# A change to a kernel

A Trainium2 kernel in raw Bass. Each change is traced through the code before it is run; then its result is given, and at the end why.

## The inputs

From the reference program:

~~~python
D_MODEL = 1024
BATCH = 1
SEQ = 256
DEPTH = 2
DEC_BATCH = 8
DEC_SEQ = 4
PAST_LEN = 1024
PAGE_SIZE = 128
HEAD_DIM = 64
N_HEADS = D_MODEL // HEAD_DIM
H_SB = N_HEADS // 2
H_MOBA = N_HEADS - H_SB
MOBA_BLOCK = 256
MOBA_TOPK = 3
NSA_HQ = N_HEADS
NSA_HKV = 4
NSA_GROUP = NSA_HQ // NSA_HKV
CMP_BLOCK = 32
CMP_STRIDE = 16
CMP_HIDDEN = 256
SLC_BLOCK = 64
SLC_TOPK = 16
WINDOW = 512
D_FF = ((8 * D_MODEL + 3 * 256 - 1) // (3 * 256)) * 256
ROPE_THETA = 10000.0
NORM_EPS = 1e-6
SB_QBLOCK = 128
GATHER_QBLOCK = 16
N_EVEN = (DEPTH + 1) // 2
N_ODD = DEPTH // 2
EVEN_IN = 3 * N_HEADS * HEAD_DIM
ODD_IN = NSA_HQ * HEAD_DIM + 6 * NSA_HKV * HEAD_DIM + 3 * NSA_HQ
NEG_BIG = -1e30
FORCE_SCORE = 1e9
kernel_name = 'hybrid_stickbreak_moba_nsa_step'
_drawn_inputs = setup_inputs
def setup_inputs(seed: int = 0) -> dict:
    key = jax.random.key(seed)
    ks = jax.random.split(key, 24)
    n_pages = PAST_LEN // PAGE_SIZE
    n_pool = (5 * DEC_BATCH * n_pages + 3) // 4
    win_eff = min(WINDOW, PAST_LEN)
    f32 = jnp.float32
    def nrm(k, shape, scale=1.0):
        return jax.random.normal(k, shape, f32) * scale
    def gain(k, shape):
        return 1.0 + 0.02 * jax.random.normal(k, shape, f32)
    page_table = jax.random.permutation(ks[0], n_pool)[:DEC_BATCH * n_pages].reshape(DEC_BATCH, n_pages).astype(jnp.int32)
    return {
        'x_prompt': nrm(ks[1], (BATCH, SEQ, D_MODEL)),
        'x_sample': nrm(ks[2], (DEC_BATCH, DEC_SEQ, D_MODEL)),
        'cache_kv0': nrm(ks[3], (N_EVEN, n_pool, PAGE_SIZE, 2, N_HEADS, HEAD_DIM)),
        'cache_kv1': nrm(ks[4], (N_ODD, n_pool, PAGE_SIZE, 4, NSA_HKV, HEAD_DIM)),
        'state_win': nrm(ks[5], (N_ODD, DEC_BATCH, win_eff, 2, NSA_HKV, HEAD_DIM)),
        'page_table': page_table,
        'g_mix0': gain(ks[6], (N_EVEN, D_MODEL)),
        'w_in0': nrm(ks[7], (N_EVEN, D_MODEL, EVEN_IN), D_MODEL ** -0.5),
        'g_q0': gain(ks[8], (N_EVEN, HEAD_DIM)),
        'g_k0': gain(ks[9], (N_EVEN, HEAD_DIM)),
        'w_out0': nrm(ks[10], (N_EVEN, N_HEADS * HEAD_DIM, D_MODEL), (N_HEADS * HEAD_DIM) ** -0.5),
        'g_mix1': gain(ks[11], (N_ODD, D_MODEL)),
        'w_in1': nrm(ks[12], (N_ODD, D_MODEL, ODD_IN), D_MODEL ** -0.5),
        'g_q1': gain(ks[13], (N_ODD, HEAD_DIM)),
        'g_k1': gain(ks[14], (N_ODD, 3, HEAD_DIM)),
        'cmp_pe': nrm(ks[15], (N_ODD, 2, CMP_BLOCK, HEAD_DIM), 0.1),
        'cmp_w1': nrm(ks[16], (N_ODD, 2, CMP_BLOCK * HEAD_DIM, CMP_HIDDEN), (CMP_BLOCK * HEAD_DIM) ** -0.5),
        'cmp_w2': nrm(ks[17], (N_ODD, 2, CMP_HIDDEN, HEAD_DIM), CMP_HIDDEN ** -0.5),
        'w_out1': nrm(ks[18], (N_ODD, NSA_HQ * HEAD_DIM, D_MODEL), (NSA_HQ * HEAD_DIM) ** -0.5),
        'g_ffn': gain(ks[19], (DEPTH, D_MODEL)),
        'w_gu': nrm(ks[20], (DEPTH, D_MODEL, 2 * D_FF), D_MODEL ** -0.5),
        'w_down': nrm(ks[21], (DEPTH, D_FF, D_MODEL), D_FF ** -0.5),
    }
def setup_inputs(seed=0):
    import zlib
    import numpy as np
    out = dict(_drawn_inputs(seed))
    spreads = {}
    factors = {'g_mix0': 2.722,
     'g_q0': 8.0,
     'g_k0': 5.224,
     'g_mix1': 2.819,
     'g_q1': 8.0,
     'g_k1': 4.141,
     'g_ffn': 2.985,
     'cmp_pe': 4.449}
    for name, (base, spread) in spreads.items():
        noise = np.random.default_rng([zlib.crc32(name.encode()), seed]).standard_normal(out[name].shape)
        drawn = base * np.exp(spread * noise) if base else spread * noise
        out[name] = __import__('jax').numpy.asarray(drawn.astype(out[name].dtype))
    for name, factor in factors.items():
        out[name] = (out[name] * factor).astype(out[name].dtype)
    return out
~~~

## The kernel

This version passes the check below. Parts that the changes do not touch are left out, as marked.

~~~python
from contextlib import ExitStack
import concourse.bass as bass
from concourse import mybir
import numpy as np
F32 = mybir.dt.float32
I32 = mybir.dt.int32
ALU = mybir.AluOpType
ACT = mybir.ActivationFunctionType
AX = mybir.AxisListType.X
P = 128
D = 1024
KD = D // P
TP, NB, NQ = 256, 8, 4
# ... lines 14 to 17 left out
HD, NH, NKV = 64, 16, 4
# ... lines 19 to 26 left out
NCS = PAST // 16 - 1
NCP = TP // 16 - 1
CH = 256
# ... lines 30 to 38 left out
NG, XB, XW = NCS // 3, 5, 170
# ... lines 40 to 47 left out
def constants():
# ... lines 49 to 64 left out
    co, si = np.cos(ang).astype(np.float32), np.sin(ang).astype(np.float32)
# ... lines 66 to 90 left out
def trunk(nc, off, x_prompt, x_sample, cache_kv0, cache_kv1, state_win, page_table, w_in0, w_out0, w_in1, w_out1,
# ... lines 92 to 94 left out
    with ctx:
        def sb(name, cols, dt=F32, rows=P):
            return ctx.enter_context(nc.sbuf_tensor(name, [rows, cols], dt))
        def sem(name):
            return ctx.enter_context(nc.semaphore(name))
        hT = sb("hT", KD * T)[:].rearrange("p (k t) -> p k t", t=T)
        xT = sb("xT", KD * T)[:].rearrange("p (k t) -> p k t", t=T)
        oT = xT
        y_early = xT.rearrange("p k t -> p (k t)")[:, 0:2 * 512].rearrange("p (t n) -> p t n", t=2)
        ring_t = sb("ring", SLOTS * SLOTW)
        ring = ring_t[:].rearrange("p (s n) -> p s n", s=SLOTS)
        narrow = ring_t[:].rearrange("p (s n) -> p s n", n=NARROW)
        proj_t = sb("proj", 3 * N0)
        proj = proj_t[:].rearrange("p (t n) -> p t n", t=3)
# ... lines 109 to 114 stand in the diff
        big = sb("big", 2 * 8 * 512)
        KT = big[:].rearrange("p (b i n) -> p b i n", b=2, i=8)
        actT = big[:, 0:FT * T].rearrange("p (f t) -> p f t", t=T)
        XS = [big[:, i * 8 * XW:(i + 1) * 8 * XW].rearrange("p (o n) -> p o n", o=8) for i in range(XB)]
# ... lines 119 to 124 left out
        R = sb("rows", 4 * RW)[:].rearrange("p (r n) -> p r n", r=4)
        pq = sb("pq", 2944)
# ... lines 127 to 130 left out
        KR = [x.rearrange("p (h o n) -> p h o n", h=NKV, o=8)
# ... lines 132 to 137 left out
        tsum = [big[:, FT * T:FT * T + HK * HT], qT.rearrange("p k t -> p (k t)")[:, 0:HK * HT], pq[:, 0:HK * HT],
                proj_t[:, 3 * N0 - HK * HT:3 * N0]]
        tsum = [x.rearrange("p (k n) -> p k n", k=HK) for x in tsum]
        hidp = pq[:, 2304:2304 + 4 * 64].rearrange("p (j n) -> p j n", j=4)
# ... lines 142 to 148 stand in the diff
        gc = sb("gc", 4 * KD)
        gr = sb("gr", 6 * HD)
        pec = sb("pec", 32)
        cb = sb("cb", 4)
        rt = sb("rt", 3)
        rst = R[:, 3, 0:T]
        smp_t = sb("smp", 2 * P)
        smp = smp_t[:].rearrange("p (b n) -> p b n", b=2)
        pages = sb("pages", NB * NPG, I32, 1)
        ss = sb("ss", 3 * 28)[:].rearrange("p (t n) -> p t n", t=3)
        gates = sb("gates", 3 * 48)[:].rearrange("p (t n) -> p t n", t=3)
        gp = sb("gp", NH * 6)[:].rearrange("p (h n) -> p h n", h=NH)
        gs = sb("gs", 12)[:].rearrange("p (g n) -> p g n", g=4)
        st = sb("st", 96)
        osm = sb("osm", 2 * HD)[:].rearrange("p (b n) -> p b n", b=2)
        ps = [ctx.enter_context(nc.psum_tensor(f"ps{i}", [P, 512], F32)) for i in range(8)]
# ... lines 165 to 174 left out
        s_gain, s_io, s_const, s_kv, s_out, s_w1 = (sem(n) for n in ("s_gain", "s_io", "s_const", "s_kv", "s_out", "s_w1"))
# ... lines 176 to 191 left out
        a_e, a_w, a_t = [sem(f"pexp{i}") for i in L2], [sem(f"pweights{i}") for i in L2], [sem(f"pturned{i}") for i in L2]
        a_te, a_pv, a_oe = [sem(f"pkept{i}") for i in L2], [sem(f"pvdone{i}") for i in L2], [sem(f"pokept{i}") for i in L2]
# ... lines 194 to 198 left out
        r_w, r_t, r_te = [sem(f"dweights{i}") for i in L2], [sem(f"dturned{i}") for i in L2], [sem(f"dkept{i}") for i in L2]
# ... lines 200 to 203 left out
        c_b, c_x, c_h, c_he, c_w, c_we = (sem(n) for n in ("cmp_weights_summed", "cmp_data_summed", "cmp_hidden", "cmp_silu", "cmp_out", "cmp_kept"))
        c_a, c_y, s_w2 = sem("cmp_doubled"), sem("cmp_combined"), sem("cmp_last_weights")
        c_g = sem("cmp_second_data_summed")
        p_h, p_he, p_w, p_we = (sem(n) for n in ("pcmp_hidden", "pcmp_silu", "pcmp_out", "pcmp_kept"))
        m_s, m_m, m_e, m_w = (sem(n) for n in ("pcs_scores", "pcs_shifted", "pcs_exp", "pcs_weights"))
# ... lines 209 to 235 left out
        w1_h = cmp_w1[0].rearrange("k (i p) n -> p k i n", p=P)
# ... lines 237 to 377 left out
        def cmp_out(u, si, n):
            return ps[2 * (u % 2) + si // 2][:, (si % 2) * 169:(si % 2) * 169 + n]
# ... lines 380 to 386 left out
        def _(sp):
            n_first = off["group"][0]
            sp.dma_start(ct[:, 0:n_first], consts[:, 0:n_first]).then_inc(s_io, 16)
            for t in range(2):
                sp.dma_start(proj[:, t, 0:D], x_prompt[0, t * P:(t + 1) * P, :]).then_inc(s_io, 16)
            sp.dma_start(proj[0:TS, 2, 0:D], x_sample.rearrange("b q d -> (b q) d")).then_inc(s_io, 16)
            sp.dma_start(gc[:], gcol).then_inc(s_gain, 16)
            def late_constants():
# ... lines 395 to 398 left out
                sp.dma_start(w2[:, :, :, :], cmp_w2[0].rearrange("k (h p) n -> p k h n", p=P)).then_inc(s_const, 16)
            for name, _, _ in plan:
# ... lines 401 to 404 left out
                if kind == "w1r":
                    sp.wait_ge(t_p[0], 12)
                    sp.wait_ge(s_kv, 48)
                    for t in range(2):
                        sp.dma_start(proj[:, t, 0:8 * CH].rearrange("p (i n) -> p i n", n=CH),
                                     w1_h[:, 0, 8 * t:8 * t + 8, :]).then_inc(s_w1, 16)
# ... lines 411 to 456 left out
                for dst, src in jobs:
                    if isinstance(src, tuple):
                        c, b, pg, part = src
# ... lines 460 to 466 left out
            sp.dma_start(yp[0][:, 512:1024], proj[:, 0, 512:1024]).then_inc(s_io, 16)
            sp.wait_ge(y_d, 1)
            sp.dma_start(yp[1][:, 512:1024], proj[:, 1, 512:1024]).then_inc(s_io, 16)
            sp.wait_ge(y_e, 4)
            sp.wait_ge(y_d, 2)
            sp.dma_start(y_sample.rearrange("b q d -> (b q) d"), proj[0:TS, 2, 0:D]).then_inc(s_io, 16)
            sp.wait_ge(s_io, 64 + 16 * 5)
        @block.tensor
        def _(pe):
            mm = nc.tensor.matmul
# ... lines 477 to 492 left out
            def mean_cols(i):
                pe.wait_ge(n_ac, i + 1)
                mm(ps[7][:, 0:T], C("mean"), sqT[:, 0, :], start=True, stop=True).then_inc(n_ps, 1)
# ... lines 496 to 521 left out
            def turn_qk(l, which):
                for i in which:
# ... lines 524 to 535 left out
                    cols = [c + j * P for j in range(4)] if c is not None else [1536, 1664, 2048, 2176]
# ... lines 537 to 540 left out
            def prompt0():
                def scores(j):
# ... lines 543 to 551 left out
                    for e in range(2):
                        mm(s[e][:, P:3 * P], q[e][:, P:2 * P], k[e][:, 0:2 * P], start=True, stop=True).then_inc(a_s[0], 1)
                def turn_w(h):
                    pe.wait_ge(a_w[0], h + 1)
                    if h >= 2:
                        pe.wait_ge(a_te[0], h - 1)
                    for j in range(3):
                        last = turn(ps[2 + h % 2][:, j * P:(j + 1) * P], R[:, 3, (h % 2) * 384 + j * P:(h % 2) * 384 + (j + 1) * P])
                    last.then_inc(a_t[0], 1)
                def values(j):
                    pe.wait_ge(a_te[0], 2 * j + 2)
# ... lines 563 to 631 left out
            def turn_weights0(g, i):
                if i == 0:
                    pe.wait_ge(r_w[0], 2 * (g + 1))
# ... lines 635 to 643 left out
                last.then_inc(r_t[0], 1)
# ... lines 645 to 739 left out
            def second(kp):
                pe.wait_ge(c_he, 2 * kp + 2)
                if kp >= 1:
                    pe.wait_ge(c_we, kp)
                if backs_before[kp]:
                    pe.wait_ge(v_e[0], backs_before[kp])
                bank = ps[7 if kp < 7 else 0]
                for b2 in range(2):
                    if kp < 4:
                        for par in range(2):
                            for e in range(2):
                                for hf in range(2):
                                    a = b2 * 252 + (2 * e + par) * NCS
                                    last = mm(bank[par * 64:par * 64 + 64, b2 * P + e * NCS:b2 * P + (e + 1) * NCS], w2[:, 0, hf, :],
                                              hid[:, hf, a:a + NCS], start=hf == 0, stop=hf == 1)
                    else:
                        for h in range(NKV):
                            for hf in range(2):
                                a = b2 * 252 + h * NCS
                                last = mm(bank[0:NCS, b2 * KVW + h * HD:b2 * KVW + (h + 1) * HD], hid[:, hf, a:a + NCS], w2[:, 1, hf, :],
                                          start=hf == 0, stop=hf == 1)
                last.then_inc(c_w, 1)
# ... lines 762 to 776 left out
            def product(i, part):
                kp, hf, si, u = i // 8, i // 4 % 2, i % 4, i // 4
                s, n = PRODUCTS[si], 169 if kp % 4 == 0 else 168
                if part == 0:
                    if i == 0:
                        pe.wait_ge(r_ps[0], 5)
                        pe.wait_ge(r_sg, 5)
                        pe.wait_ge(s_w1, 32)
                    if i == 32:
                        pe.wait_ge(s_w1, 64)
                    if i == 36:
                        pe.wait_ge(s_w2, 32)
                    if i in (2, 3, 34, 35, 38, 39):
                        pe.wait_ge(c_b, 2 * (kp // 4 + hf * (kp == 4)) + si - 1)
                    if si == 0 and u >= 2:
                        pe.wait_ge(c_y, u - 1)
                    if hf == 0:
# ... lines 794 to 803 stand in the diff
                kv = j // 2
                q = [qT[64 * e:64 * e + 64, j, :] for e in range(2)]
                for br in range(2):
                    k = [kT[64 * e:64 * e + 64, 4 * br + kv, :] for e in range(2)]
                    for e in range(2):
                        mm(ps[2 * e + br][:, 0:P], q[e][:, 0:P], k[e][:, 0:P], start=True, stop=True)
                    for e in range(2):
                        last = mm(ps[2 * e + br][:, P:3 * P], q[e][:, P:2 * P], k[e][:, 0:2 * P], start=True, stop=True)
                        if br == 1:
                            last.then_inc(a_s[1], 1)
            def compress_prompt():
                NW = NKV * 16 - 1
# ... lines 816 to 822 left out
                def turn_hidden(k):
                    pe.wait_ge(p_he, 2 * k + 1)
                    for hf in range(2):
                        last = turn(ps[7 - k][:, hf * 64:hf * 64 + NW], hid_rows[0:NW, k, hf * P:(hf + 1) * P], NW)
# ... lines 827 to 832 left out
                products(1, 0, 4)
                turn_qk(1, (9,))
# ... lines 835 to 847 stand in the diff
                        last = mm(ps[4][0:NCP, h * HD:(h + 1) * HD], hidp[:, 2 + hf, h * 16:h * 16 + NCP], w2[:, 1, hf, :],
                                  start=hf == 0, stop=hf == 1)
                last.then_inc(p_w, 1)
# ... lines 851 to 875 stand in the diff
                    else:
                        pe.wait_ge(m_w, 1)
                    for j in range(4):
# ... lines 879 to 885 stand in the diff
                    pe.wait_ge(m_v, 3)
                    pe.wait_ge(m_k, 1 if j < 4 else 2)
                    o = [ps[7][64 * e:64 * e + 64, 0:TP] for e in range(2)]
                    X = [PTp[:, (2 * j + e) % 4, :] for e in range(2)]
                    for e in range(2):
                        r = 32 * ((2 * j + e) % 4)
                        mm(o[e], vcp[r:r + NCP, kv * HD:(kv + 1) * HD], XC[r:r + NCP, kv * 256:(kv + 1) * 256], start=True, stop=False)
                    for br in range(2):
                        v = NQ1 + (3 + 2 * br) * KVW + kv * HD
                        for e in range(2):
                            mm(o[e], proj[:, 0, v:v + HD], X[e][:, br * 384:br * 384 + 256], start=False, stop=False)
                        for e in range(2):
                            last = mm(o[e][:, P:2 * P], proj[:, 1, v:v + HD], X[e][:, br * 384 + 256:br * 384 + 384],
                                      start=False, stop=br == 1)
# ... lines 900 to 906 stand in the diff
                    if j >= 2:
                        values(j - 1)
                    if j == 2:
                        turn_compressed(1)
                    if j < NH // 2:
# ... lines 912 to 944 left out
            def importance(g):
# ... lines 946 to 948 left out
                mm(ps[4][:, 0:64], C("group"), R[:, 2, (g % 2) * 256:(g % 2) * 256 + 64], start=True, stop=True).then_inc(i_p, 1)
            def turn_weights1(g):
                if g < 3:
                    kept_k1(pe, 2 * g + 3, 5)
                pe.wait_ge(r_w[1], g + 1)
                for i in range(4):
# ... lines 955 to 967 left out
                    last.then_inc(r_t[1], 1)
# ... lines 969 to 1061 left out
        def _(act):
            f = nc.scalar.activation
            def copy(out, in_):
                return f(out, in_, ACT.Copy)
            for j in range(2):
                for t in range(3):
                    act.wait_ge(io_t, 3 * j + t + 1)
                    v = ps[2 * t + j][:, :].rearrange("p (i n) -> p i n", i=4)
                    copy(hT[:, 4 * j:4 * j + 4, t * P:t * P + WT[t]], v[:, :, 0:WT[t]]).then_inc(x_e, 1)
# ... lines 1071 to 1074 left out
            def project_in(l):
# ... lines 1076 to 1086 left out
                for i, n in enumerate(IN_ORDER[l]):
                    w = nin[l][n]
                    b = (i % 2) * 3
                    for t in range(2):
                        act.wait_ge(in_p[l], 3 * i + t + 1)
                        f(proj[:, t, n * 512:n * 512 + w], ps[b + t][:, 0:w], ACT.Copy, scale=rt[:, t:t + 1]).then_inc(in_e[l], 1)
# ... lines 1093 to 1099 left out
                    else:
                        f(proj[0:TS, 2, n * 512:n * 512 + w], ps[b + 2][0:TS, 0:w], ACT.Copy, scale=rt[0:TS, 2:3]).then_inc(in_e[l], 1)
# ... lines 1102 to 1130 left out
            def prompt0():
# ... lines 1132 to 1145 left out
                def keep(h):
                    act.wait_ge(a_t[0], h + 1)
                    if h >= 2:
                        act.wait_ge(a_pv[0], h - 1)
                    copy(PTp[:, h % 2, 0:384], ps[2 + h % 2][:, 0:384]).then_inc(a_te[0], 1)
                def keep_out(h):
                    if h % 2 == 1:
                        act.wait_ge(a_pv[0], h + 1)
                        copy(oT[:, h // 2, 0:TP], ps[4 + (h // 2) % 2][:, 0:TP]).then_inc(a_oe[0], 1)
# ... lines 1155 to 1162 left out
            def keep_k0(lo, hi):
                for cc in range(lo, hi):
                    for p in range(0, 8, 2):
# ... lines 1166 to 1169 left out
                        copy(KT[:, cc % 2, p, :], ps[5 + i % 3][:, :]).then_inc(k_a[0], 1)
                        if (cc, p // 2) in EARLY_TURNS:
                            keep_p0(0, EARLY_TURNS.index((cc, p // 2)))
            def sigmoids0(g):
                act.wait_ge(k_s[0], 64 * (g + 1))
                act.wait_ge(k_n[0], g + 1)
                if g:
                    act.wait_ge(r_t[0], 6 * g)
# ... lines 1178 to 1196 left out
            def keep_p0(g, i):
                y, c0 = i // 3, 4 * (i % 3)
                act.wait_ge(r_t[0], g * 6 + i + 1)
# ... lines 1200 to 1215 left out
            def keep_cmp(kp, g):
# ... lines 1217 to 1221 left out
                for par in range(2):
                    last = copy(KR[b2][par * 64:par * 64 + 64, 2 * i2, :, 32 * half:32 * half + 32],
                                x[:, :, :, par].rearrange("p n o -> p o n"))
                last.then_inc(k_a[1], 1)
            def double(u):
                n = 169 if u // 2 % 4 == 0 else 168
                act.wait_ge(c_h, 4 * (u + 1))
                if u >= 1:
                    act.wait_ge(c_y, u)
# ... lines 1231 to 1242 stand in the diff
                if kp >= 1:
                    act.wait_ge(c_w, kp)
                j = 2 * (kp // 4) + hf
                f(hid[:, hf, :], pq[:, 2048:2048 + 504], ACT.Silu, scale=0.5, bias=cb[:, j:j + 1]).then_inc(c_he, 1)
            def prompt1():
                def probs(h):
                    act.wait_ge(a_m[1], 2 * h + 2)
                    W, b = R[:, h % 3, :], 16 * (h % 3)
                    for j, (lo, hi) in enumerate(((0, 128), (128, 384), (384, 512), (512, 768))):
                        last = f(W[:, lo:hi], W[:, lo:hi], ACT.Exp, scale=SC, bias=st[:, b + 4 + j:b + 5 + j],
# ... lines 1253 to 1263 stand in the diff
                    f(Wc, Wc, ACT.Exp, scale=SC).then_inc(m_e, 1)
                def keep_compressed(half):
                    act.wait_ge(m_t, half + 1)
                    copy(XC[:, half * 512:(half + 1) * 512], ps[6][:, :]).then_inc(m_k, 1)
                def keep_out(h):
                    if h % 2 == 1:
                        act.wait_ge(a_pv[1], h + 1)
                        copy(oT[:, h // 2, 0:TP], ps[7][:, 0:TP]).then_inc(a_oe[1], 1)
                probs(0)
                for h in range(NH):
# ... lines 1274 to 1296 left out
            def keep_k1(b):
                for i in range(0, 6, 2 - b % 2):
# ... lines 1299 to 1301 left out
                    copy(KT[:, b % 2, i, :], ps[6 + i % 2][:, :]).then_inc(k_a[2], 1)
            def keep_p1(g):
                for i in range(4):
                    act.wait_ge(r_t[1], 4 * g + i + 1)
# ... lines 1306 to 1322 left out
            for step in steps:
# ... lines 1324 to 1329 left out
                elif step[0] == "product" and step[2] == 1:
                    u, si = step[1] // 4, step[1] % 4
# ... lines 1332 to 1339 stand in the diff
            squares(1, o_e[0])
            ffn(0)
            squares(2, d_e[0])
            project_in(1)
            for k in range(2):
                act.wait_ge(p_h, 2 * k + 1)
                copy(hid_rows[0:63, k, :], ps[PCMP_BANKS[k]][0:63, 0:CH]).then_inc(p_he, 1)
# ... lines 1347 to 1349 left out
                for hf in range(2):
                    j = 2 * k + hf
                    last = f(hidp[:, j, 0:63], ps[7 - k][:, hf * 64:hf * 64 + 63], ACT.Silu, bias=cb[:, j:j + 1])
                last.then_inc(p_he, 1)
# ... lines 1354 to 1372 left out
            for t in range(2):
                act.wait_ge(io_t, 7 + t)
                copy(y_early[:, t, :], ps[6 + t][:, :]).then_inc(y_e, 1)
            act.wait_ge(s_kv, 48 + 16 * 5 + 16 * NB)
            act.wait_ge(io_t, 9)
            copy(proj[:, 0, 512:1024], ps[0][:, :]).then_inc(y_e, 1)
            act.wait_ge(io_t, 11)
            copy(proj[0:TS, 2, 0:512], ps[2][0:TS, :]).then_inc(y_e, 1)
        @block.vector
        def _(dve):
            v = nc.vector
            chained = [0]
            def link(ins):
                chained[0] += 1
                ins.then_inc(ch, 1)
                dve.wait_ge(ch, chained[0])
# ... lines 1389 to 1407 left out
            def norm_rope(l):
                A, B = R[:, 0, 0:512], R[:, 1, 0:512]
                h0 = 0
                for gi, (n, c, H, g) in enumerate(ROPED[l]):
# ... lines 1412 to 1414 left out
                    for t in range(3):
                        w = WT[t]
                        X = proj[0:w, t, c:c + H * HD]
# ... lines 1418 to 1427 left out
                    for t in range(3):
                        w = WT[t]
                        X = proj[0:w, t, c:c + H * HD].rearrange("p (h d) -> p h d", h=H)
                        a = A[0:w, 0:H * HD].rearrange("p (h d) -> p h d", h=H)
                        b = B[0:w, 0:H * HD].rearrange("p (h d) -> p h d", h=H)
                        co, si = C("cos", t * HD, (t + 1) * HD, w), C("sin", t * HD, (t + 1) * HD, w)
# ... lines 1434 to 1438 left out
                        tt(X, a, b, ALU.add).then_inc(q_d[l], 1)
                        dve.wait_ge(q_d[l], 3 * gi + t + 1)
                    h0 += H
            def prompt0():
# ... lines 1443 to 1458 left out
                def second(h):
                    b, S, K, W, E = views(h)
                    if h < 8:
                        dve.wait_ge(a_g, h + 1)
                        if h >= 2:
                            dve.wait_ge(a_w[0], h - 1)
                        v.tensor_tensor_scan(E[:, 0:128][:, ::-1], K[:, 0:128][:, ::-1], C("notpast")[:, ::-1], 1.0, ALU.mult, ALU.max)
                        link(v.tensor_tensor_scan(E[:, 257:385][:, ::-1], K[:, 256:384][:, ::-1], C("notpast")[:, ::-1], 1.0,
                                                  ALU.mult, ALU.max))
                        v.tensor_tensor_scan(E[:, 129:257][:, ::-1], K[:, 128:256][:, ::-1], zero.broadcast_to([P, 128]),
                                             E[:, 257:258], ALU.mult, ALU.max)
                        tt(S[:, 0:128], S[:, 0:128], C("strict"), ALU.mult)
                        link(tt(S[:, 256:384], S[:, 256:384], C("strict"), ALU.mult))
                        if h >= 2:
                            dve.wait_ge(a_t[0], h - 1)
                        tt(W[:, 0:128], S[:, 0:128], E[:, 1:129], ALU.mult)
                        tt(W[:, 128:384], S[:, 128:384], E[:, 130:386], ALU.mult).then_inc(a_w[0], 1)
                    else:
                        dve.wait_ge(a_e[0], h - 7)
                        link(v.reciprocal(st[:, 8 * b + 6:8 * b + 8], st[:, 8 * b + 4:8 * b + 6]))
                        dve.wait_ge(a_t[0], h - 1)
                        ts(W[:, 0:128], K[:, 0:128], st[:, 8 * b + 6:8 * b + 7], None, ALU.mult)
                        ts(W[:, 128:384], K[:, 128:384], st[:, 8 * b + 7:8 * b + 8], None, ALU.mult).then_inc(a_w[0], 1)
# ... lines 1482 to 1498 left out
            def scores0(g):
                dve.wait_ge(k_s[0], 64 * (g + 1))
                dve.wait_ge(k_n[0], g + 1)
                if g:
                    dve.wait_ge(r_t[0], 6 * g)
# ... lines 1504 to 1517 left out
            def sticks0(g):
# ... lines 1519 to 1524 left out
                tt(G[:, 0:n], G[:, 0:n], E[:, 1:n + 1], ALU.mult).then_inc(r_w[0], 1)
            def soft0(g):
# ... lines 1527 to 1529 left out
                ts(S[:, 0:n], S[:, 0:n], st[:, 45:46], None, ALU.mult).then_inc(r_w[0], 1)
            def pick(l, i):
                H = (8, NKV)[l]
# ... lines 1533 to 1545 left out
            def ffn(l):
# ... lines 1547 to 1560 left out
                def norm_x():
# ... lines 1562 to 1568 left out
                    tt(t[0], b[0][1], b[0][0], ALU.subtract).then_inc(u_x, 1)
                    tt(t[2], b[1][1], b[0][1], ALU.subtract).then_inc(u_x, 1)
                    dve.wait_ge(u_x, NUX * l + 3)
                    tt(t[1], b[1][1], t[0], ALU.subtract).then_inc(u_x, 1)
                    dve.wait_ge(u_x, NUX * l + 5)
                    tt(t[3], b[1][0], t[1], ALU.subtract).then_inc(u_x, 1)
# ... lines 1575 to 1600 left out
                def sum_act(lo, hi):
# ... lines 1602 to 1604 left out
                    tt(t[2], a[1][1], a[0][1], ALU.subtract).then_inc(d_x, 1)
                    tt(t[1], a[1][1], t[0], ALU.subtract).then_inc(d_x, 1)
                    dve.wait_ge(d_x, NDX * l + (3 if lo == 0 else 6))
                    tt(t[3], a[1][0], t[1], ALU.subtract).then_inc(d_x, 1)
# ... lines 1609 to 1642 left out
                for n in range(1, GU_STEPS):
# ... lines 1644 to 1650 left out
                    if n == 6:
                        dve.wait_ge(u_e[l], HK // 2 + 1)
                        tt(tsum[0], act[0][1], act[0][0], ALU.subtract).then_inc(d_x, 1)
# ... lines 1654 to 1670 left out
            def sum_chunks(kp, si):
# ... lines 1672 to 1674 left out
                before = 4 * kp + si - XB
                if before >= 0:
                    dve.wait_ge(c_h, 8 * (before // 4) + 4 + before % 4 + 1)
                X = XS[(4 * kp + si) % XB]
                x = chunk_starts(0)
                a, b, op = chunk_pair(x, s)
                last = tt(X[:, :, 0:84].rearrange("p o (h m) -> p h o m", h=NKV), a, b, op)
                if p == 0:
                    lo, hi = (pec[:, k * 16 + 8 * e:k * 16 + 8 * e + 8].unsqueeze(2) for e in range(2))
                    last = ts(X[:, :, 168:169], lo if s == 0 else hi, -1.0 if s == 2 else 1.0, None, ALU.mult)
# ... lines 1685 to 1699 stand in the diff
                m3 = cmp_out(u, 3, n)
                dve.wait_ge(c_a, u + 1)
                if u >= 1:
                    dve.wait_ge(c_he, u)
                link(tt(s, t, m3, ALU.add))
                tt(yc[:, 0:n, 1], t, m3, ALU.subtract)
# ... lines 1706 to 1710 left out
                tt(yc[:, 0:n, 2], s, twice[:, 1, 0:n], ALU.subtract).then_inc(c_y, 1)
# ... lines 1712 to 1720 left out
            def prompt1():
                dve.wait_ge(g_s, 1)
                for t in range(2):
                    gv = gates[:, t, :].rearrange("p (h r) -> p h r", r=3)
                    for j, br in enumerate(GATE_ORDER):
                        if br:
                            last = v.tensor_copy(gp[:, :, 2 * j + t], gv[:, :, br])
# ... lines 1728 to 1736 stand in the diff
                    two = W[:, 0:768].rearrange("p (r n) -> p r n", r=2)
                    return W, b, ((two[:, :, 0:128], 0, 4, 2), (two[:, :, 128:384], 1, 4, 2))
                def first(h):
                    W, b, parts = views(h)
# ... lines 1741 to 1747 stand in the diff
                    for x, lo, hi, step in parts:
                        last = v.reduce_max(st[:, b + lo:b + hi:step], x, AX)
                    link(last)
                    ts(st[:, b + 4:b + 8], st[:, b:b + 4], -SC, None, ALU.mult).then_inc(a_m[1], 1)
                def second(h):
                    W, b, parts = views(h)
                    dve.wait_ge(a_e[1], h + 1)
                    link(v.reciprocal(st[:, b + 12:b + 16], st[:, b + 8:b + 12]))
                    link(tt(st[:, b + 12:b + 16], st[:, b + 12:b + 16], gp[:, h, 0:4], ALU.mult))
                    for x, lo, hi, step in parts:
                        last = tt(x, x, rep(st[:, b + 12 + lo:b + 12 + hi:step], 2, x.shape[2]), ALU.mult)
# ... lines 1759 to 1766 stand in the diff
                    link(last)
                    link(v.reduce_max(stat, Wc, AX))
                    tt(Wc, Wc, rep(stat, 3, NCP), ALU.subtract).then_inc(m_m, 1)
                def weigh_compressed():
                    dve.wait_ge(m_e, 1)
                    link(v.reduce_sum(stat, Wc, AX))
                    link(v.reciprocal(st[:, 48:80], st[:, 48:80]))
                    x = st[:, 48:80].rearrange("p (q t r) -> p q t r", q=4, t=2)
# ... lines 1775 to 1787 stand in the diff
                for i in range(1, 6, 2):
                    dve.wait_ge(k_p[2], 6 * b + i + 1)
# ... lines 1790 to 1792 left out
            def cmp_rows(g):
# ... lines 1794 to 1796 left out
                if g >= 1:
                    dve.wait_ge(r_w[1], g)
                if g >= 2:
                    dve.wait_ge(r_t[1], 4 * (g - 1))
# ... lines 1801 to 1815 left out
            def rows1(g):
                dve.wait_ge(k_s[1], 12 * (g + 1))
                if g:
                    dve.wait_ge(r_t[1], 4 * g)
# ... lines 1820 to 1836 left out
                ts(W[:, 0:WIN + TS], W[:, 0:WIN + TS], st[:, 49:50], None, ALU.mult).then_inc(r_w[1], 1)
# ... lines 1838 to 1906 left out
            v.tensor_copy(proj[:, 1, 512:1024], ps[1][:, :]).then_inc(y_d, 1)
            dve.wait_ge(io_t, 12)
            v.tensor_copy(proj[0:TS, 2, 512:1024], ps[3][0:TS, :]).then_inc(y_d, 1)
        @block.gpsimd
        def _(pool):
# ... lines 1912 to 1924 left out
            def sum_second(kp):
                pool.wait_ge(k_a[1], 8 * kp + 8)
                pool.wait_ge(k_d[1], 8 * kp + 8)
                for si in range(4):
                    before = 4 * kp + si - XB
                    if before >= 0:
                        pool.wait_ge(c_h, 8 * (before // 4) + 4 + before % 4 + 1)
# ... lines 1932 to 1950 left out
            for t in range(2):
                pool.dma_start(kv[t], proj[:, t, D:N0]).then_inc(s_kv, 16)
            pool.dma_start(kv0_sample[0].rearrange("b q two h d -> (b q) (two h d)"), proj[0:TS, 2, D:N0]).then_inc(s_kv, 16)
# ... lines 1954 to 1963 left out
            for name, _, _ in ringed:
# ... lines 1965 to 1968 left out
                for dst, (c, b, pg, part) in page_jobs_cmp(ring[:, place[name], :], name[1], 1):
                    pool.dma_start(dst, c[page(pool, b, pg), :, part, :].rearrange("g s n -> (g s) n")).then_inc(s_half[place[name]], 16)
# ... lines 1971 to 1981 left out
            for t in range(2):
                rows = slice(t * P, (t + 1) * P)
                pool.dma_start(kv1_prompt[0, 0, rows].rearrange("p k h d -> p (k h d)"), proj[:, t, NQ1:NQ1 + 4 * KVW]).then_inc(s_kv, 16)
                pool.dma_start(win_prompt[0, 0, rows].rearrange("p k h d -> p (k h d)"), proj[:, t, NQ1 + 4 * KVW:NQ1 + 6 * KVW]).then_inc(s_kv, 16)
            pool.dma_start(kv1_sample[0].rearrange("b q k h d -> (b q) (k h d)"), proj[0:TS, 2, NQ1:NQ1 + 4 * KVW]).then_inc(s_kv, 16)
            for b in range(NB):
                pool.dma_start(flat_win[b, WIN - NQ:WIN, :], proj[b * NQ:(b + 1) * NQ, 2, NQ1 + 4 * KVW:NQ1 + 6 * KVW]).then_inc(s_kv, 16)
# ... lines 1989 to 1998 left out
            for h in range(NH):
                kvh = h // 4
                kp, e, s = kvh // 2, kvh % 2, h % 2
# ... lines 2002 to 2008 stand in the diff
                pool.wait_ge(m_v, j)
            for name, _, _ in slim:
                for _, freed, value in freed_before(name):
                    pool.wait_ge(freed, value)
                for dst, (c, b, pg, part) in page_jobs1(narrow[:, place[name], :], *name)[NPG // 2:]:
                    pool.dma_start(dst, c[page(pool, b, pg), :, part, :].rearrange("g s n -> (g s) n")).then_inc(s_half[place[name]], 16)
# ... lines 2015 to 2018 left out
_OUTS = [(1, TP, D), (NB, NQ, D), (1, 1, TP, 2, NH, HD), (1, NB, NQ, 2, NH, HD), (1, 1, TP, 4, NKV, HD),
         (1, NB, NQ, 4, NKV, HD), (1, 1, TP, 2, NKV, HD), (1, NB, WIN, 2, NKV, HD)]
# ... lines 2021 to 2041 left out
~~~

## The check

Each version is built for the chip and then run in the instruction-level simulator with its race detector on. The run must end, and the outputs must be finite and agree with the reference within bounds. A version can fail by a data race, a semaphore race, a deadlock, NaN or inf, wrong values, a read of memory that it has not written, or a refusal by the build. The simulator fills memory that was never written with NaN and refuses most reads of bytes that still belong to an earlier tile.

## Change 1, to the kernel above

~~~diff
--- before.py
+++ after.py
@@ -109,6 +109,12 @@
         def w1s(s, o):
             t, c = ((0, o), (2, o), (o // 4, 8 + o % 4), (1, o))[s]
             return proj[:, t, c * CH:(c + 1) * CH]
+        def w1v(s, o, hf):
+            if s in (1, 2):
+                return w1s(s, o)[:, hf * P:(hf + 1) * P]
+            if hf == 1:
+                return w1s(s, o)[:, 0:P]
+            return R[:, 1 if s == 0 else 0, o * P:(o + 1) * P]
         qT = sb("qT", KD * T)[:].rearrange("p (k t) -> p k t", t=T)
         kT = sb("kT", KD * T)[:].rearrange("p (k t) -> p k t", t=T)
         x2T, sqT = qT, kT
@@ -142,7 +148,7 @@
         hid_rows = pq[:, 1024:1024 + 2 * CH].rearrange("p (k n) -> p k n", k=2)
         kc = sb("kc", NB * 2 * NCS)[:].rearrange("p (b i n) -> p b i n", b=NB, i=2)
         vc = sb("vc", NB * KVW)[:].rearrange("p (b n) -> p b n", b=NB)
-        kcp = sb("kcp", NKV * NCP)[:].rearrange("p (h n) -> p h n", h=NKV)
+        kcp = sb("kcp", NKV * 2 * NCP)[:].rearrange("p (h e n) -> p h e n", h=NKV, e=2)
         vcp = sb("vcp", KVW)
         w2 = sb("w2", 4 * HD)[:].rearrange("p (k h n) -> p k h n", k=2, h=2)
         ct = sb("ct", sum(n for _, n in off.values()))
@@ -794,10 +800,20 @@
                         pe.wait_ge(c_x, 4 * kp + si + 1)
                         pe.wait_ge(c_g, 4 * kp + si + 1)
                 for o in range(4 * part, 4 * part + 4):
-                    last = mm(cmp_out(u, si, n), w1s(s, o)[:, hf * P:(hf + 1) * P], XS[(4 * kp + si) % XB][:, o, 0:n],
+                    w = w1s(s, o)[:, hf * P:(hf + 1) * P] if kp < 4 else w1v(s, o, hf)
+                    last = mm(cmp_out(u, si, n), w, XS[(4 * kp + si) % XB][:, o, 0:n],
                               start=o == 0, stop=o == 7)
                 if part == 1:
                     last.then_inc(c_h, 1)
+            def compressed_scores():
+                pe.wait_ge(p_we, 1)
+                pe.wait_ge(p_he, 2)
+                for j in range(NH // 2):
+                    for t in range(2):
+                        a = (j // 2 * 2 + t) * 4 * NCP + j % 2 * 2 * NCP
+                        last = mm(ps[7][:, a:a + 2 * NCP], qT[:, j, t * P:(t + 1) * P],
+                                  kcp[:, j // 2, :, :], start=True, stop=True)
+                last.then_inc(m_s, 1)
             def prompt_scores(j):
                 if j >= 1:
                     pe.wait_ge(a_m[1], 4 * j - 1)
@@ -835,13 +851,15 @@
                 products(1, 4, 12)
                 turn_qk(1, (10,))
                 products(1, 12, 16)
+                pe.wait_ge(p_he, 2)
                 pe.wait_ge(t_e[1], 11)
+                for dh in range(2):
+                    for hf in range(2):
+                        last = mm(ps[4][dh * 64:dh * 64 + 64, 256:256 + NW], w2[:, 0, hf, :], hidp[:, hf, 0:NW], start=hf == 0, stop=hf == 1)
+                last.then_inc(p_w, 1)
                 prompt_scores(0)
                 turn_hidden(1)
-                pe.wait_ge(p_he, 2)
-                for dh in range(2):
-                    for hf in range(2):
-                        mm(ps[5][dh * 64:dh * 64 + 64, 0:NW], w2[:, 0, hf, :], hidp[:, hf, 0:NW], start=hf == 0, stop=hf == 1)
+                compressed_scores()
                 pe.wait_ge(p_he, 4)
                 for h in range(NKV):
                     for hf in range(2):
@@ -851,25 +869,13 @@
             def prompt1():
                 def turn_w(h):
                     pe.wait_ge(a_w[1], h + 1)
-                    if h >= 1:
-                        pe.wait_ge(a_te[1], h)
                     W = R[:, h % 3, :]
                     for br in range(2):
+                        if h >= 1:
+                            pe.wait_ge(a_te[1], 2 * h - 1 + br)
                         for j in range(3):
                             last = turn(ps[4 + br][:, j * P:(j + 1) * P], W[:, br * 384 + j * P:br * 384 + (j + 1) * P])
-                    last.then_inc(a_t[1], 1)
-                def compressed_scores():
-                    pe.wait_ge(p_we, 1)
-                    for e in range(2):
-                        if e == 1:
-                            pe.wait_ge(m_s, 1)
-                        for j in range(NH // 2):
-                            for t in range(2):
-                                h = 2 * j + e
-                                a = (h // 4 * 2 + t) * 4 * NCP + h % 4 * NCP
-                                last = mm(ps[6][:, a:a + NCP], qT[64 * e:64 * e + 64, j, t * P:(t + 1) * P],
-                                          kcp[64 * e:64 * e + 64, j // 2, :], start=True, stop=True)
-                        last.then_inc(m_s, 1)
+                        last.then_inc(a_t[1], 1)
                 def turn_compressed(half):
                     if half:
                         pe.wait_ge(m_k, 1)
@@ -879,7 +885,7 @@
                         last = turn(ps[6][:, j * P:(j + 1) * P], R[:, 3, (4 * half + j) * P:(4 * half + j + 1) * P])
                     last.then_inc(m_t, 1)
                 def values(j):
-                    pe.wait_ge(a_te[1], 2 * j + 2)
+                    pe.wait_ge(a_te[1], 4 * j + 4)
                     if j >= 1:
                         pe.wait_ge(a_oe[1], j)
                     kv = j // 2
@@ -900,7 +906,6 @@
                             if br == 1:
                                 last.then_inc(a_pv[1], 1)
                 prompt_scores(1)
-                compressed_scores()
                 for j in range(NH // 2 + 1):
                     if 1 <= j and j + 1 < NH // 2:
                         prompt_scores(j + 1)
@@ -1231,12 +1236,18 @@
                 f(twice[:, 0, 0:n], cmp_out(u, 0, n), ACT.Copy, scale=2.0)
                 f(twice[:, 1, 0:n], cmp_out(u, 1, n), ACT.Copy, scale=2.0)
                 copy(half_sum[0][:, 0:n], cmp_out(u, 2, n)).then_inc(c_a, 1)
-            def load_value_weights(hf):
-                cols = slice(hf * P, (hf + 1) * P)
-                act.wait_ge(c_h, 28 + 4 * hf)
+            def load_value_block(t):
+                if t == 0:
+                    act.wait_ge(r_w[0], 3)
+                else:
+                    act.wait_ge(r_t[0], 9)
+                act.dma_start(R[:, 1 - t, 0:8 * P].rearrange("p (i n) -> p i n", n=P),
+                              w1_h[:, 1, 8 * t:8 * t + 8, 0:P]).then_inc(s_w1, 16)
+            def load_second_half():
+                act.wait_ge(c_h, 28)
                 for t in range(2):
-                    act.dma_start(proj[:, t, 0:8 * CH].rearrange("p (i n) -> p i n", n=CH)[:, :, cols],
-                                  w1_h[:, 1, 8 * t:8 * t + 8, cols]).then_inc((s_w1, s_w2)[hf], 16)
+                    act.dma_start(proj[:, t, 0:8 * CH].rearrange("p (i n) -> p i n", n=CH)[:, :, 0:P],
+                                  w1_h[:, 1, 8 * t:8 * t + 8, P:2 * P]).then_inc(s_w2, 16)
             def silu_cmp(u):
                 kp, hf = u // 2, u % 2
                 act.wait_ge(c_y, u + 1)
@@ -1253,11 +1264,12 @@
                                  accum_out=st[:, b + 8 + j:b + 9 + j])
                     last.then_inc(a_e[1], 1)
                 def keep(h):
-                    act.wait_ge(a_t[1], h + 1)
+                    act.wait_ge(a_t[1], 2 * h + 1)
                     if h >= 4:
                         act.wait_ge(a_pv[1], h - 3)
                     X = PTp[:, h % 4, :]
-                    copy(X[:, 0:384], ps[4][:, 0:384])
+                    copy(X[:, 0:384], ps[4][:, 0:384]).then_inc(a_te[1], 1)
+                    act.wait_ge(a_t[1], 2 * h + 2)
                     copy(X[:, 384:768], ps[5][:, 0:384]).then_inc(a_te[1], 1)
                 def exp_all_compressed():
                     act.wait_ge(m_m, 1)
@@ -1332,8 +1344,10 @@
                     if si == 1 and u >= 1:
                         silu_cmp(u - 1)
                     if si == 3:
-                        if u in (6, 7):
-                            load_value_weights(u - 6)
+                        if u in (4, 5):
+                            load_value_block(u - 4)
+                        if u == 6:
+                            load_second_half()
                         double(u)
                         if u == 15:
                             silu_cmp(15)
@@ -1685,15 +1699,20 @@
                 last.then_inc(c_x, 1)
             def sum_w1(k, hf=0):
                 cols = slice(hf * P, (hf + 1) * P) if k else slice(0, CH)
+                raw = slice(0, P) if k else cols
                 def part(t, c):
+                    if k and not hf and c < 8:
+                        return R[:, 1 - t, c * P:(c + 4) * P].rearrange("p (i n) -> p i n", n=P)
+                    return proj[:, t, c * CH:(c + 4) * CH].rearrange("p (i n) -> p i n", n=CH)[:, :, raw]
+                def total(t, c):
                     return proj[:, t, c * CH:(c + 4) * CH].rearrange("p (i n) -> p i n", n=CH)[:, :, cols]
                 dve.wait_ge(s_w2 if hf else s_w1, 32 if hf else 32 * (k + 1))
                 if k:
                     dve.wait_ge(c_h, 28 + 4 * hf)
-                tt(part(2, 0), part(0, 0), part(1, 0), ALU.add)
-                tt(part(2, 4), part(0, 4), part(1, 4), ALU.add).then_inc(c_b, 1)
-                tt(part(0, 8), part(0, 0), part(1, 0), ALU.subtract)
-                tt(part(1, 8), part(0, 4), part(1, 4), ALU.subtract).then_inc(c_b, 1)
+                tt(total(2, 0), part(0, 0), part(1, 0), ALU.add)
+                tt(total(2, 4), part(0, 4), part(1, 4), ALU.add).then_inc(c_b, 1)
+                tt(total(0, 8), part(0, 0), part(1, 0), ALU.subtract)
+                tt(total(1, 8), part(0, 4), part(1, 4), ALU.subtract).then_inc(c_b, 1)
             def combine(u):
                 n = 169 if u // 2 % 4 == 0 else 168
                 t, s = half_sum[0][:, 0:n], half_sum[1][:, 0:n]
@@ -1728,9 +1747,14 @@
                         else:
                             last = ts(gp[:, :, 2 * j + t], gv[:, :, br], C("cmpany", t, t + 1), None, ALU.mult)
                 link(last)
-                def keep_prompt_compression():
-                    dve.wait_ge(p_w, 1)
-                    v.tensor_copy(kcp[:, :, :], ps[5][:, 0:NKV * 16].rearrange("p (h n) -> p h n", h=NKV)[:, :, 0:NCP])
+                link(v.memset(kcp[:, :, :, :], 0.0))
+                dve.wait_ge(p_w, 1)
+                for e in range(2):
+                    last = v.tensor_copy(kcp[e * 64:e * 64 + 64, :, e, :],
+                                         ps[4][e * 64:e * 64 + 64, 256:256 + NKV * 16].rearrange("p (h n) -> p h n", h=NKV)[:, :, 0:NCP])
+                last.then_inc(p_we, 1)
+                def keep_values_compression():
+                    dve.wait_ge(p_w, 2)
                     v.tensor_copy(vcp[0:NCP, :], ps[4][0:NCP, 0:KVW]).then_inc(p_we, 1)
                 def views(h):
                     W, b = R[:, h % 3, :], 16 * (h % 3)
@@ -1741,7 +1765,7 @@
                     A, B = ps[2 * (h % 2)], ps[2 * (h % 2) + 1]
                     dve.wait_ge(a_s[1], h + 1)
                     if h >= 3:
-                        dve.wait_ge(a_t[1], h - 2)
+                        dve.wait_ge(a_t[1], 2 * (h - 2))
                     tt(W[:, 0:384], A[:, 0:384], C("causal"), ALU.add)
                     tt(W[:, 384:768], B[:, 0:384], C("causal"), ALU.add).then_inc(a_m[1], 1)
                     dve.wait_ge(a_m[1], 2 * h + 1)
@@ -1759,8 +1783,8 @@
                     last.then_inc(a_w[1], 1)
                 stat = st[:, 48:80].rearrange("p (b r) -> p b r", b=8)
                 def shift_compressed():
-                    dve.wait_ge(m_s, 2)
-                    s4 = ps[6][:, 0:32 * NCP].rearrange("p (b r n) -> p b r n", b=8, r=4)
+                    dve.wait_ge(m_s, 1)
+                    s4 = ps[7][:, 0:32 * NCP].rearrange("p (b r n) -> p b r n", b=8, r=4)
                     for t in range(2):
                         mask = C("cmpcausal", t * NCP, (t + 1) * NCP).unsqueeze(1).unsqueeze(1).broadcast_to([P, 4, 4, NCP])
                         last = tt(Wc[:, t::2], s4[:, t::2], mask, ALU.add)
@@ -1775,13 +1799,14 @@
                     link(tt(x, x, gp[:, :, 4:6].rearrange("p (q r) t -> p q t r", q=4), ALU.mult))
                     tt(Wc, Wc, rep(stat, 3, NCP), ALU.mult).then_inc(m_w, 1)
                 first(0)
-                keep_prompt_compression()
                 for h in range(NH):
                     if h + 1 < NH:
                         first(h + 1)
+                    if h == 0:
+                        shift_compressed()
                     second(h)
                     if h == 0:
-                        shift_compressed()
+                        keep_values_compression()
                     if h == 1:
                         weigh_compressed()
             def keep_k1(b):
@@ -2002,7 +2027,7 @@
                 last = nc.gpsimd.tensor_copy(qb1[e * 64:e * 64 + 64, :, kp, h * NQ:(h + 1) * NQ],
                                              qT[s * 64:s * 64 + 64, h // 2, TP:T].rearrange("p (b q) -> p b q", q=NQ))
             last.then_inc(qb_d[1], 1)
-            pool.wait_ge(p_we, 1)
+            pool.wait_ge(p_we, 2)
             pool.wait_ge(qb_d[1], 1)
             for j in range(1, 4):
                 nc.gpsimd.tensor_copy(vcp[32 * j:32 * j + NCP, :], vcp[0:NCP, :]).then_inc(m_v, 1)
~~~

### Trace

1. The diff, in order.
 - `w1v` reads value weights from `proj` or from `R[:, 0]`/`R[:, 1]`.
 - `kcp` grows from 60 to 120 columns, laid out `(h e n)`.
 - `product` takes `w1v` for `kp >= 4`.
 - `compressed_scores` moves into `compress_prompt`: full 128-row contraction into `ps[7]`, one `m_s` increment.
 - The key output moves from `ps[5]` to `ps[4]` columns 256 on, with its own `p_w` increment.
 - `turn_w`, `keep` and `values` count `a_t[1]` and `a_te[1]` twice per head.
 - `load_value_block` and `load_second_half` replace `load_value_weights`, on `s_w1`/`s_w2`, at u = 4, 5, 6.
 - `sum_w1` reads `R` or columns 0:P.
 - DVE splits the prompt compression copy: keys before `first(0)`, values after `second(0)`; `p_we` reaches 2.
 - `shift_compressed` reads `ps[7]`, before `second(0)`. The Pool waits for `p_we` 2.

2. Weight placement. `load_value_block(0)` puts chunks 0..7 in `R[:, 1]`, and `w1v` for s = 0 returns `R[:, 1]`. t = 1 puts chunks 8..15 in `R[:, 0]`, and s = 3 returns `R[:, 0]`. `sum_w1(1, 0)` reads `R[:, 1 - t, c * P:...]`, the same rows, and `total` writes columns 0:P of the sum chunks, which `w1s(...)[:, 0:P]` reads. For hf = 1 the raw half lies in columns 0:P of `proj`, sums go to columns P:2P, and `w1v` agrees. Each row needs 1024 columns. `turn_compressed(1)` already reads `R[:, 3, 896:1024]`, so they fit.

3. Are K weights overwritten while in use? `load_second_half` waits `c_h` 28, which is u = 0..6 complete. u = 6 is the last hf = 0 key unit; u = 7 reads columns P:2P. The load writes columns 0:P only. `sum_w1(1, 1)` writes P:2P after `c_h` 32. This closes.

4. Can `s_w1 >= 32` be met by the new early loads? The load at u = 4 follows `double(3)`, which waits `c_h` 16. The PE gives those counts only after its own wait for 32 and after `c_b`, which follows the DVE wait. Both waits are therefore past. The 64 waits need all four DMAs in full, as the Trainium skill's DMA page requires ("DMA: Bandwidth & Descriptors").

5. Are the `R` rows free? `load_value_block` waits `r_w[0]` 3 and then `r_t[0]` 9. With 2 weights and 6 turns per group, 3 is the first weight set of group 1 and 9 is its first three turns. This fits K in one row and G in the other, but the assignments in `sticks0` are left out, as is the step order that decides whether these waits are reachable. Nothing printed contradicts them.

6. Index check of `compressed_scores`. For head h = 2j + e, the old column is `(h // 4 * 2 + t) * 60 + h % 4 * 15`. The new start is `(j // 2 * 2 + t) * 60 + j % 2 * 30`, with e giving +15. j = 0, t = 0 gives 0 and 15; j = 3, t = 1 gives (2 + 1)·60 + 30 = 210 and 225; j = 7, t = 1 gives 7·60 + 30 = 450, ending at 480, below 512. The contraction mixes both heads, so the off-diagonal blocks must be zero: `link(v.memset(kcp..., 0.0))` comes first, then each half copies into its own `e`. The values are right.

7. `ps[7]`. `turn_hidden(0)` writes it, and ACT's SiLU reads it with `p_he` 2, which `compressed_scores` waits for. `values(0)` writes `ps[7]` after `m_k` 1, which depends on `m_w` and hence on `shift_compressed`. This closes.

8. `ps[4]` in `compress_prompt`. Keys go to columns 256:319 after `t_e[1]` 11. DVE copies columns up to 318 only, all written. Value matmuls go to the same bank, columns 0:256. Do they collide with the DVE key copy? `compressed_scores()` precedes them on the PE and waits `p_we` 1, the end of that copy. This closes. Their start flags clear only bits, and the key groups are complete.

9. `a_t` and `a_te`. For h = 1, br = 0 waits 1 and br = 1 waits 2; `keep(0)` gives 1 after `ps[4]` and 2 after `ps[5]`. For h = 15: 29 and 30. `values(0)` waits 4, `values(7)` waits 32. `first(3)` waits `a_t[1]` 2, both turns of head 0. `keep(h)` waits 2h + 1, then 2h + 2. All agree.

10. `ps[4]` after `compress_prompt`. The value result in `ps[4][0:15, 0:256]` is read by `v.tensor_copy(vcp[0:NCP, :], ps[4][0:NCP, 0:KVW])`. The next writer is `turn_w(0)`: `turn(ps[4 + br][:, j * P:(j + 1) * P], ...)` with br = 0 writes `ps[4][:, 0:384]`. What makes it wait? For h = 0 only `pe.wait_ge(a_w[1], h + 1)`, that is `a_w[1]` 1; the `a_te` wait is skipped.

11. DVE order now: `first(0)`, `first(1)`, `shift_compressed()`, `second(0)`, `keep_values_compression()`. `second(0)` ends in `last.then_inc(a_w[1], 1)`, before the copy. Once that multiply completes, the PE may turn head 0 into `ps[4]` while DVE is only starting its read. Before the change the copy preceded `second(0)`, so `a_w[1]` 1 covered it.

12. Is there another edge? The PE's `p_we` wait is for 1, given by the key copy. The only printed wait for 2 is on the Pool: `pool.wait_ge(p_we, 2)`, feeding `m_v`, which the PE waits for only in `values`. Before the change `p_we` rose only to 1, so an unchanged hidden line cannot usefully ask for 2. The lines under `if j < NH // 2:` are left out. `turn_compressed(0)`, which waits `m_w` 1 and so would follow the copy, might stand there ahead of `turn_w(0)`; no printed line shows that. `prompt_scores(1)` asks only for `a_m[1]` 3, given by `first(1)` before the copy.

13. The overlap is the same bytes: partitions 0..14, columns 0..255. The Trainium skill's page "PSUM — Partial Sum Buffer" says a TensorE write and a VectorE access on one bank and quadrant at once is a collision, and nothing arbitrates. `ps[5]` no longer holds keys, so br = 1 adds nothing.

14. Progress. DVE waits `p_w` 1 before `first(0)`; the PE gives it after `p_he` 2 and `t_e[1]` 11, both from ACT and neither needing DVE's `first`. `p_w` 2 needs `p_we` 1 and `p_he` 4, both reachable. No cycle appears in the printed lines.

15. Weighing. The weight reshuffle, zero-padded `kcp` and doubled counts hold; the `R` row timing rests on lines left out. The fault that printed lines carry is the late `keep_values_compression`: its read of `ps[4]` is unordered with the `turn_w(0)` write released by `a_w[1]` 1. The race detector is expected to report that pair first, before any wrong value in `vcp` shows.

Verdict before the run: it fails with a data race (chance of passing: 14 in 100).

### Result

The version failed with a data race.

~~~text
PsumBankConflict: PSUM bank conflict (core 0): PE WRITE(ps4) and the earlier DVE READ(ps4) both use PSUM bank 4, partitions 0-31, and nothing orders them: the earlier instruction is DVE instruction #1038 and engine PE is only synchronized with DVE instructions through #1037.
Prior Instruction I-14491 : DVE TensorCopy wait:S[pcmp_out]>=2 out=[dt.float32@vcp_set:[[256, 15], [1, 256]]] in=[dt.float32@ps4_set:[[512, 15], [1, 256]]]  update:S[pcmp_kept]++1
Current Instruction I-9070 :  PE Matmult wait:S[pweights1]>=1 out=[dt.float32@ps4_set:[[512, 128], [1, 128]]] in=[dt.float32@ct_set:[[1792, 128], [1, 128]], dt.float32@rows_set:[[4240, 128], [1, 128]]] start_tensor_calc=True stop_tensor_calc=True is_transpose=True tile_size=(128, 128) tile_position=(0, 0) 
~~~

## Trying a fix

Steps 10 to 12 found this fault. DVE #1038 is the `vcp` copy waiting for `pcmp_out` 2; PE's `ps[4]` transpose waits only for `pweights1` 1, through #1037. The second `p_we` increment is the missing edge, so head 0 waits for it before its first transpose.

~~~diff
--- before.py
+++ after.py
@@ -874,4 +874,6 @@
                         if h >= 1:
                             pe.wait_ge(a_te[1], 2 * h - 1 + br)
+                        elif br == 0:
+                            pe.wait_ge(p_we, 2)
                         for j in range(3):
                             last = turn(ps[4 + br][:, j * P:(j + 1) * P], W[:, br * 384 + j * P:br * 384 + (j + 1) * P])
~~~

The added wait orders `turn_w(0)` after the value copy and keeps that copy behind `second(0)`. It adds no cycle: the copy needs `p_w` 2, which the PE gives at the end of `compress_prompt`, before any `turn_w`. No count or space total changes. Later heads follow through queue order. The remaining risk is a hidden consumer of the doubled `a_t[1]` or `a_te[1]` counts, which the stopped run may not have reached. Chance of passing: 86 in 100.

The patched version passed the check.

The patched version passed, though not on a chip, so the added wait is reachable and the hidden consumers that the forecast feared show no fault in this check. It cures the fault: `turn_w(0)` now follows the copy's completion. It adds only that edge and gives up only the chance of turning head 0 before the values are kept. The late copy stays as the change placed it.

## Why change 1 failed

A write to a PSUM bank needs an edge from the last read that another engine makes in the same quadrants of that bank, and an increment given before a read in the reader's program cannot supply one. The `a_te[1]` waits free the bank only from the second head on. Before the change, `keep_prompt_compression()` stood ahead of `second(0)`, so the first `a_w[1]` increment came after the read.

A chip is exposed as well: by the Trainium skill's page "PSUM — Partial Sum Buffer", the meeting of write and read raises `PSUM_COLLISION`, and the turn could overwrite values before they are copied.

The trace in hindsight. The forecast before the first run was right, and for the right cause. Steps 10 and 11 decided it, and step 10 named the bank of the message; the partitions 0..14 of step 13 lie within the 0-31 that the message gives.

Step 12 left open whether a hidden `turn_compressed(0)` or another edge ordered the pair. The message settles that none does. The pass of the patched version settles, for this check, the `R` row timing of step 5 and the progress of step 14, which both rested partly on left-out lines. It also agrees with the column arithmetic of step 6 and the counts of step 9.

To carry over. When a change moves a PSUM evacuation later in an engine's program, find the next write by another engine to the same quadrants of that bank and check that an increment it waits for still comes after the read, above all on the first trip, where slot-reuse waits are skipped.
